# A change to a kernel

A Trainium2 kernel in Tile. Each change is traced through the code before it is run; then its result is given, and at the end why.

## The inputs

From the reference program:

~~~python
D_MODEL = 2048
BATCH = 1
SEQ = 256
DEPTH = 1
GDN_HEADS = D_MODEL // 256
GDN_HEAD_DIM = 128
GDN_WIDTH = GDN_HEADS * GDN_HEAD_DIM
CONV_WIDTH = 4
CHUNK = 64
DSA_HEADS = D_MODEL // 256
DSA_HEAD_DIM = 128
DSA_WIDTH = DSA_HEADS * DSA_HEAD_DIM
IDX_HEADS = D_MODEL // 256
IDX_HEAD_DIM = 64
TOPK_MAX = 256
Q_BLOCK = 128
REL_BUCKETS = 32
REL_MAX_DIST = 128
D_FF = -(-8 * D_MODEL // (3 * 256)) * 256
DEEPNORM_ALPHA = (2 * DEPTH) ** 0.25
DEEPNORM_BETA = (8 * DEPTH) ** -0.25
LN_EPS = 1e-5
RMS_EPS = 1e-6
SPLIT_SIZES = (
    3 * GDN_WIDTH,
    GDN_HEADS,
    GDN_HEADS,
    GDN_WIDTH,
    DSA_WIDTH, DSA_WIDTH, DSA_WIDTH,
    IDX_HEADS * IDX_HEAD_DIM,
    IDX_HEAD_DIM,
    IDX_HEADS,
    D_MODEL,
    D_MODEL,
)
D_IN = sum(SPLIT_SIZES)
kernel_name = 'hybrid_gdn_dsa_deepnorm_block'
_drawn_inputs = setup_inputs
def setup_inputs(seed: int = 0) -> dict:
    key = jax.random.key(seed)
    ks = jax.random.split(key, 16)
    f32 = jnp.float32
    def nrm(k, shape, scale):
        return jax.random.normal(k, shape, f32) * scale
    x = nrm(ks[0], (BATCH, SEQ, D_MODEL), 1.0)
    rel_bias = nrm(ks[1], (REL_BUCKETS, DSA_HEADS), 0.5)
    w_in = nrm(ks[2], (DEPTH, D_MODEL, D_IN), D_MODEL ** -0.5)
    conv_w = nrm(ks[3], (DEPTH, CONV_WIDTH, 3 * GDN_WIDTH), CONV_WIDTH ** -0.5)
    a_log = jnp.log(jax.random.uniform(ks[4], (DEPTH, GDN_HEADS), f32, 1.0, 16.0))
    dt = jnp.exp(jax.random.uniform(ks[5], (DEPTH, GDN_HEADS), f32, math.log(1e-3), math.log(1e-1)))
    dt_bias = dt + jnp.log(-jnp.expm1(-dt))
    gdn_norm_w = 1.0 + nrm(ks[6], (DEPTH, GDN_HEAD_DIM), 0.02)
    w_branch_a = nrm(ks[7], (DEPTH, GDN_WIDTH, D_MODEL), GDN_WIDTH ** -0.5)
    w_branch_b = nrm(ks[8], (DEPTH, DSA_WIDTH, D_MODEL), DSA_WIDTH ** -0.5)
    w_out = nrm(ks[9], (DEPTH, D_MODEL, D_MODEL), DEEPNORM_BETA * D_MODEL ** -0.5)
    ln1_g = 1.0 + nrm(ks[10], (DEPTH, D_MODEL), 0.02)
    ln1_b = nrm(ks[11], (DEPTH, D_MODEL), 0.02)
    w_ffn_in = nrm(ks[12], (DEPTH, D_MODEL, 2 * D_FF), D_MODEL ** -0.5)
    w_ffn_out = nrm(ks[13], (DEPTH, D_FF, D_MODEL), DEEPNORM_BETA * D_FF ** -0.5)
    ln2_g = 1.0 + nrm(ks[14], (DEPTH, D_MODEL), 0.02)
    ln2_b = nrm(ks[15], (DEPTH, D_MODEL), 0.02)
    return {'x': x, 'rel_bias': rel_bias, 'w_in': w_in, 'conv_w': conv_w, 'a_log': a_log,
            'dt_bias': dt_bias, 'gdn_norm_w': gdn_norm_w, 'w_branch_a': w_branch_a,
            'w_branch_b': w_branch_b, 'w_out': w_out, 'ln1_g': ln1_g, 'ln1_b': ln1_b,
            'w_ffn_in': w_ffn_in, 'w_ffn_out': w_ffn_out, 'ln2_g': ln2_g, 'ln2_b': ln2_b}
def setup_inputs(seed=0):
    import zlib
    import numpy as np
    out = dict(_drawn_inputs(seed))
    spreads = {}
    factors = {'gdn_norm_w': 23.3,
     'ln1_g': 2.751,
     'ln1_b': 2.789,
     'ln2_g': 21.509,
     'ln2_b': 21.274,
     'rel_bias': 6.121}
    for name, (base, spread) in spreads.items():
        noise = np.random.default_rng([zlib.crc32(name.encode()), seed]).standard_normal(out[name].shape)
        drawn = base * np.exp(spread * noise) if base else spread * noise
        out[name] = __import__('jax').numpy.asarray(drawn.astype(out[name].dtype))
    for name, factor in factors.items():
        out[name] = (out[name] * factor).astype(out[name].dtype)
    return out
~~~

## The kernel

This version passes the check below. Parts that the changes do not touch are left out, as marked.

~~~python
import math
from contextlib import ExitStack
import concourse.bass as bass
import concourse.tile as tile
from concourse import mybir
from concourse._compat import with_exitstack
F32 = mybir.dt.float32
F32R = mybir.dt.float32r
U32 = mybir.dt.uint32
AF = mybir.ActivationFunctionType
OP = mybir.AluOpType
AX = mybir.AxisListType
PSUM = bass.MemoryType.PSUM
DRAM = bass.MemoryType.DRAM
P = 128
S = 256
D = 2048
KT = D // P
H = 8
NTB = S // P
D_FF = 5632
FT = D_FF // P
ALPHA = 2.0 ** 0.25
LN_EPS = 1e-5
RMS_EPS = 1e-6
HD_SCALE = 128 ** -0.5
BIG = 1e30
TAKEN = -3e38
TOPK = 64
LEAD = 70
LN1_AHEAD = ((20, 20, 20), (38, 32, 22))
X1T_WAIT = ((5, 1, 1, 1), (6, 1, 2, 2))
# ... lines 33 to 42 stand in the diff
OUT_AT = (8, 9, 10)
LN2_LOAD = (5, 7, 9, 11)
FETCH = (6, 8, 11, 14, 15, 18)
HELD = 4
N_WARM = 9
C_ID, C_TRI, C_ONE, C_M1, C_M2, C_M3, C_LV, C_SH = 0, 128, 256, 384, 512, 640, 768, 960
C_N = 1088
@with_exitstack
def block_kernel(ctx: ExitStack, tc: tile.TileContext, xT, x, cpack, onehot, relb, convw, alog, dtb, gnw,
                 ws, wws, win, wz, wgt, wba, wbb, woa, wob, wfi, wfg, wfo, ln1g, ln1b, ln2g, ln2b, out):
    nc = tc.nc
    cst = ctx.enter_context(tc.tile_pool(name="cst", bufs=1, side="left"))
    wp = ctx.enter_context(tc.tile_pool(name="wp", bufs=4, side="left"))
    sm = ctx.enter_context(tc.tile_pool(name="sm", bufs=1, side="left"))
    acc = ctx.enter_context(tc.tile_pool(name="acc", bufs=4, space=PSUM))
    aux = ctx.enter_context(tc.tile_pool(name="aux", bufs=4, space=PSUM))
    dr = ctx.enter_context(tc.tile_pool(name="dr", bufs=1, space=DRAM))
    def ps_aux():
        return aux.tile([P, 512], F32, name="aux", tag="aux")
    def ps_acc():
# ... lines 63 to 65 left out
    def chunk(src, pool=None, lead=LEAD):
        n = src.shape[1]
        pool = pool or wp
        with tc.high_priority(offset=lead):
            raw = wp.tile([P, n], F32, name="raw", tag="raw")
            nc.sync.dma_start(raw, src)
            hi = pool.tile([P, n], F32R, name="hi", tag="hi")
            nc.scalar.copy(hi, raw)
            lo = pool.tile([P, n], F32R, name="lo", tag="lo")
            nc.vector.tensor_sub(lo, raw, hi.bitcast(F32))
        return hi, lo
# ... lines 77 to 79 left out
    def start(gen, at_once=False):
        chains.append([gen, clock[0] + (next(gen) if at_once else 0)])
# ... lines 82 to 96 left out
    def event(name):
        done[name] = clock[0]
# ... lines 99 to 101 left out
    def ws_mm(pss, hi, lo, k0, kn, rh, rl, ncol):
        per = hi.shape[1] // (ncol * P)
        hv = hi.rearrange("p (k c) -> p k c", k=per)
        lv = lo.rearrange("p (k c) -> p k c", k=per)
        for kk in range(per):
            k = k0 + kk
            for c in range(ncol):
                o = pss[c // 2][:, (c % 2) * S:(c % 2 + 1) * S]
# ... lines 110 to 116 left out
    def group_ws(srcs):
        pss = [ps_acc(), ps_acc()]
        for ci, src in enumerate(srcs):
            hi, lo = chunk(src)
            hv = hi.rearrange("p (k c) -> p k c", k=4)
            lv = lo.rearrange("p (k c) -> p k c", k=4)
            for kk in range(4):
# ... lines 124 to 128 left out
                for c in range(2):
                    nc.tensor.matmul(pss[c][:, :S], lv[:, kk, cs[c]], xh[:, k, :], start=False, stop=(k == KT - 1),
# ... lines 131 to 133 left out
    def join(dst, ps):
        t = p1.tile([P, S], F32, name="half2", tag="half2", bufs=2)
        nc.scalar.copy(t, ps[:, S:])
        nc.vector.tensor_add(dst, ps[:, :S], t)
    def xs_mm(ps, hi, lo, ci, n, lh, ll, tb):
        hv = hi.rearrange("p (k c) -> p k c", k=2)
        lv = lo.rearrange("p (k c) -> p k c", k=2)
# ... lines 141 to 147 left out
    def block_xs(srcs, lh, ll, ps=ps_acc):
        pss = [ps(), ps()]
        for ci, src in enumerate(srcs):
            hi, lo = chunk(src)
            for tb in range(NTB):
                xs_mm(pss[tb], hi, lo, ci, len(srcs), lh, ll, tb)
            tick()
        return pss
    def block_xs_stag(srcs, lh, ll, extra, after):
        pss = [ps_acc(), ps_acc()]
        n = len(srcs)
        held = []
        for ci, src in enumerate(srcs):
            hi, lo = chunk(src, extra if n - 8 <= ci < n - 4 else None)
            xs_mm(pss[0], hi, lo, ci, n, lh, ll, 0)
            if ci < n - 8:
                xs_mm(pss[1], hi, lo, ci, n, lh, ll, 1)
            else:
                held.append((ci, hi, lo))
            tick()
        after(0, pss[0])
        for ci, hi, lo in held:
            xs_mm(pss[1], hi, lo, ci, n, lh, ll, 1)
            tick()
        after(1, pss[1])
    def split(hi, lo, src):
        nc.scalar.copy(hi, src)
        nc.vector.tensor_sub(lo, src, hi.bitcast(F32))
    def bc(ap, shape):
        return ap.to_broadcast(shape)
    def mm3(o, sh, sl, hi, lo, first, last):
        nc.tensor.matmul(o, sh, hi, start=first, stop=False)
        nc.tensor.matmul(o, sh, lo, start=False, stop=False)
        nc.tensor.matmul(o, sl, hi, start=False, stop=last)
    def pair_chunks(src, q, pool=None):
        return [chunk(src[2 * q + j], pool) for j in range(2)]
    def plain(bank, cks, sh, sl, q, j, n, tb, last, first=False):
        k = 2 * q + (j + n) % 2
        ts = slice(tb * P, tb * P + P)
        hi, lo = cks[j]
        cs = slice(n * 512, (n + 1) * 512)
        mm3(bank[2 * tb + n], sh[:, k, ts], sl[:, k, ts], hi[:, cs], lo[:, cs], first and j == 0, last and j == 1)
    def plain_pair(bank, src, sh, sl, q, first, last):
        cks = pair_chunks(src, q)
        for j in range(2):
            for n in range(2):
# ... lines 194 to 223 stand in the diff
        mm3(bank[1], *form(3), *b22, False, False)
        mm3(bank[0], sh[:, kb, t0], sl[:, kb, t0], *b21, False, False)
        tick()
        mm3(wbank[3], *form(0), *t1, first, last)
        mm3(wbank[2], *form(2), *t3, first, last)
        mm3(wbank[1], *form(1), *t2, first, last)
        mm3(bank[2], sh[:, kb, t1s], sl[:, kb, t1s], *t4, False, False)
        tick()
    def forms(g, a1, a2, b1, b2):
        nc.vector.tensor_sub(g[0], a2, b2)
# ... lines 234 to 243 left out
    X2 = [xpool.tile([P, KT // 4, 2, S], F32R, name=f"X2_{i}") for i in range(4)]
    XH = [t[:, :, 0] for t in X2]
    XL = [t[:, :, 1] for t in X2]
    class KV:
        def __init__(self, tiles):
            self.t = tiles
# ... lines 250 to 253 left out
    rp = ctx.enter_context(tc.tile_pool(name="rp", bufs=1, side="left", reuse_waits="tile"))
    ph1 = ExitStack()
    p1 = ph1.enter_context(tc.tile_pool(name="p1", bufs=1, side="left"))
    def T(name, shape, dtype=F32, tag=None):
        return p1.tile(shape, dtype, name=name, tag=tag or name)
    s_kT, s_qT = (rp.tile([P, H, S], F32, name=n, tag=f"x1_{tb}") for tb, n in enumerate(("s_kT", "s_qT")))
    s_vT = T("s_vT", [P, H, S])
    s_rv = T("s_rv", [P, NTB, H, P])
    s_mn = T("s_mn", [P, NTB, H, P])
    s_u = T("s_u", [P, NTB * H, P])
    s_t = T("s_t", [P, NTB * H, P])
    s_in = T("s_in", [P, NTB, H, P])
    s_bm = T("s_bm", [P, H, S])
# ... lines 267 to 274 stand in the diff
    alog_t = T("alog", [P, H])
    dtb_t = T("dtb", [P, H])
    cw = T("cw", [P, 24, 4])
    gnw_t = T("gnw", [P, 1])
    oneh = s_e.rearrange("p a h d -> p (a h d)")
    def C(o, n=P, p=P):
        return cp[:p, o - P:o - P + n]
    def t16(name):
        return T(name, [P, NTB, H])
    bidx = [0]
# ... lines 285 to 293 left out
            start(chain(c, group_ws([wws[b, k] for k in range(4)]), ev if c else None, *args))
    def join_chain(c, pss, ev, dst, free=None):
        if free:
            yield free
        for i, ps in enumerate(pss):
            join(dst[:, c + i], ps)
        if ev:
            event(ev)
    def need(*names):
        for n in names:
# ... lines 304 to 311 stand in the diff
    nc.vector.memset(s_bm[:, 0], 0.0)
    a = ps_aux()
    for _ in range(N_WARM):
        nc.tensor.matmul(a[:, :P], s_bm[:, 0, :P], s_bm[:, 0, P:], start=True, stop=True)
    pk = ps_aux()
    pss = [ps_acc(), ps_acc()]
    srcs = w_in_block()
    for i in range(8):
        k0 = 2 * i
        parts = [srcs[i]] if i > 2 else [srcs[i][:, :512], srcs[i][:, 512:]]
        for j, src in enumerate(parts):
            k, n = k0 + j, 2 // len(parts)
# ... lines 324 to 326 left out
            hi, lo = chunk(src, lead=0)
            ws_mm(pss, hi, lo, k0 + j, KT, xh, xl, 4)
        if i % 2:
            ww = slice((i - 1) * 256, (i + 1) * 256)
            nc.sync.dma_start(wsr[:, ww], ws[i // 2])
            split(wsh[:, ww], wsl[:, ww], wsr[:, ww])
            ws_mm([pk], wsh[:, ww], wsl[:, ww], k0 - 2, KT, xh, xl, 1)
        if i == 5:
            nc.sync.dma_start(ident, cpack[:, C_ID:C_ID + P])
            nc.sync.dma_start(cp, cpack[:, P:])
            for dst, src in ((cw, convw), (alog_t, alog), (dtb_t, dtb), (oneh[:32, :384], onehot),
                             (oneh[:32, 384:392], relb), (gnw_t, gnw)):
                nc.sync.dma_start(dst, src)
    smT = T("smT", [P, S])
    nc.scalar.copy(smT, pk[:, :S])
    kiT = T("kiT", [P, S])
    smt = T("smt", [P, NTB, 24])
    tab = T("tab", [H, 384])
    d_tab = dr.tile([16, H, 384], F32, name="d_tab")
    gc, egc, beta = t16("gc"), t16("egc"), t16("beta")
    kd = T("kd", [P, H])
# ... lines 348 to 350 left out
    def rsqrt(dst, src, n):
        nc.gpsimd.tensor_tensor(dst, src, n, op=OP.pow)
    def taps(y, src, c):
        nc.scalar.activation(y, src, AF.Copy, scale=cw[:, c, 3:4])
        for j in (1, 2, 3):
            nc.vector.scalar_tensor_tensor(y[:, j:], src[:, :S - j], cw[:, c, 3 - j:4 - j], y[:, j:],
                                           op0=OP.mult, op1=OP.add)
    def conv_first(dst, pss):
        for i in range(4):
            taps(dst[:, i, :], pss[i // 2][:, (i % 2) * S:(i % 2 + 1) * S], 8 + i)
        nc.scalar.activation(dst[:, 0:4], dst[:, 0:4], AF.Silu)
    def conv_chain(c, pss, ev, dst, c0):
        pres = []
        for ps in pss:
            pre = p1.tile([P, S], F32, name="pre", tag="pre", bufs=2)
# ... lines 366 to 368 left out
        for i, pre in enumerate(pres):
            taps(dst[:, c + i, :], pre, c0 + c + i)
        yield 1
        nc.scalar.activation(dst[:, c:c + 2], dst[:, c:c + 2], AF.Silu)
        if ev:
            event(ev)
    def v4(a):
        return a.rearrange("p (h j) -> p h j", h=4)
    def quad(fn, ps=ps_aux):
# ... lines 378 to 381 left out
    def gates_chain():
        yield 1
        a = ps_aux()
        nc.tensor.matmul(a[:, :S], C(C_SH, P, 64), smT[0:64, :], start=True, stop=True)
        nc.vector.tensor_copy(kiT, a[:, :S])
        a = ps_aux()
        for tb in range(NTB):
            nc.tensor.transpose(a[:, tb * 24:(tb + 1) * 24], smT[64:88, tb * P:(tb + 1) * P], ident[64:88, 64:88])
        nc.vector.tensor_copy(smt.rearrange("p a b -> p (a b)"), a[:, :48])
        a = ps_aux()
        nc.tensor.matmul(a[:H, :384], oneh[:32, 384:392], oneh[:32, :384], start=True, stop=True)
        nc.scalar.copy(tab, a[:H, :384])
        nc.gpsimd.dma_start(d_tab.rearrange("r h x -> h r x"), bc(tab[:, None, :], [H, 16, 384]))
        u = t16("u")
        nc.vector.tensor_add(u, smt[:, :, 8:16], bc(dtb_t[:, None, :], [P, NTB, H]))
# ... lines 397 to 402 left out
        ea = T("ea", [P, H])
        nc.scalar.activation(ea, alog_t, AF.Exp)
        w1 = t16("w1")
        nc.vector.tensor_scalar(w1, eu, 1.0, None, op0=OP.add)
        dl = t16("dl")
        nc.vector.scalar_tensor_tensor(dl, w1, -1.0, eu, op0=OP.add, op1=OP.subtract)
# ... lines 409 to 415 left out
        nc.vector.scalar_tensor_tensor(sp, u, 0.0, lw, op0=OP.max, op1=OP.add)
        g = t16("g")
        nc.vector.scalar_tensor_tensor(g, sp, -1.0, bc(ea[:, None, :], [P, NTB, H]), op0=OP.mult, op1=OP.mult)
        nc.vector.tensor_scalar(eb, eb, 1.0, None, op0=OP.add)
        nc.vector.reciprocal(beta, eb)
        yield 5
        a = ps_aux()
# ... lines 423 to 425 left out
        a = ps_aux()
# ... lines 427 to 430 left out
        for tb in range(NTB):
            s_t4 = s_e[:, tb]
            for hh in range(2):
                hs = slice(hh * 4, hh * 4 + 4)
                a = quad(lambda o, i: nc.tensor.transpose(o, bc(gc[:, tb, hh * 4 + i:hh * 4 + i + 1], [P, P]), ident))
                nc.vector.tensor_tensor(s_t4[:, hs, :], v4(a), bc(gc[:, tb, hs, None], [P, 4, P]), op=OP.subtract)
            nc.vector.tensor_tensor(s_mn[:, tb], bc(C(C_M1)[:, None, :], [P, H, P]), s_t4, op=OP.subtract)
            nc.vector.tensor_tensor(s_in[:, tb], bc(C(C_M2)[:, None, :], [P, H, P]), s_t4, op=OP.add)
            nc.scalar.activation(s_mn[:, tb], s_mn[:, tb], AF.Exp)
            nc.scalar.activation(s_in[:, tb], s_in[:, tb], AF.Exp)
            yield 1
        nc.gpsimd.memset(s_u, 0.0)
        event("decay")
    def sumsq_q(h0):
# ... lines 445 to 447 left out
        for tb in range(NTB):
            a = quad(lambda o, i: nc.tensor.transpose(o, sq[:, i, tb * P:(tb + 1) * P], ident))
            nc.vector.tensor_reduce(ssq[:, tb, h0:h0 + 4, None], v4(a), axis=AX.X, op=OP.add)
# ... lines 451 to 454 left out
    def merge(b):
        n = P // (2 * b)
        hi = (64, P) if n == 1 else (0, P)
        w = 64 if n == 1 else 96
        uv = s_u.rearrange("p t (n two b) -> p t n two b", two=2, b=b)
        if n == 1:
            mp, up = mnv[:, :, 0:64], s_u[:, :, 0:64]
        else:
            mp = s_sq.rearrange("p (t c) -> p t c", c=64)
            up = s_e.rearrange("p a h d -> p (a h d)")[:, 0:1024].rearrange("p (t c) -> p t c", c=64)
            nc.scalar.copy(up.rearrange("p t (n b) -> p t n b", n=n), uv[:, :, :, 0, :])
        for q in range(2):
            a = ps_aux()
            for i in range(8):
                t = q * 8 + i
                nc.tensor.matmul(a[0:64, i * 64:(i + 1) * 64], mp[hi[0]:hi[1], t, :], uv[hi[0]:hi[1], t, :, 1, :],
                                 start=True, stop=True)
            dst = s_ak[0:64, q * 512:(q + 1) * 512]
            if q % 2:
                nc.vector.tensor_copy(dst, a[0:64])
            else:
                nc.scalar.copy(dst, a[0:64])
                yield 1
        for q in range(4):
            a = ps_aux()
            for i in range(4):
                nc.tensor.transpose(a[0:64, i * w:(i + 1) * w], up[0:w, q * 4 + i, :], ident[0:w, 0:w])
            dst = s_t[0:64, q * 4:q * 4 + 4, 0:w]
            src = a[0:64, 0:4 * w].rearrange("p (t d) -> p t d", t=4)
            if q % 2:
                nc.vector.tensor_copy(dst, src)
# ... lines 486 to 490 left out
        for q in range(2):
# ... lines 492 to 496 left out
            dst = uv[0:w, q * 8:q * 8 + 8, :, 1, :]
# ... lines 498 to 503 left out
    def key_chain():
# ... lines 505 to 508 left out
        for tb in range(NTB):
            for hh in range(2):
# ... lines 511 to 514 left out
                hs = slice(hh * 4, hh * 4 + 4)
# ... lines 516 to 519 left out
                nc.vector.tensor_scalar(ssk[:, tb, hs], ssk[:, tb, hs], RMS_EPS, None, op0=OP.add)
                nc.vector.reciprocal(rk2[:, tb, hs], ssk[:, tb, hs])
                nc.vector.scalar_tensor_tensor(nb[:, tb, hs], rk2[:, tb, hs], -1.0, beta[:, tb, hs],
# ... lines 523 to 529 left out
        nc.scalar.copy(s_sq.rearrange("p (t n b) -> p t n b", n=2, b=32),
                       mnv.rearrange("p t (n two b) -> p t n two b", two=2, b=32)[:, :, :, 0, :])
        nc.vector.tensor_mul(nbe, nb, egc)
        nc.gpsimd.tensor_mul(rkb, rk, beta)
        sef = s_e.rearrange("p a h d -> p (a h d)")
# ... lines 535 to 545 left out
        for i in range(1, 32):
            m, j = (i + 1) // 2, i + i % 2
            nc.vector.tensor_tensor(td[:, :m, :j], xd[:, :m, :j], bc(md[:, i:i + 1, :j], [P, m, j]), op=OP.mult)
            nc.vector.tensor_reduce(xd[:, :m, i:i + 1], td[:, :m, :j], axis=AX.X, op=OP.add)
# ... lines 550 to 552 left out
        for h in range(2):
            nc.scalar.dma_start(d_x.rearrange("b t (m two) j -> two (b t) m j", two=2)[h], xd[h * 64:h * 64 + 64])
        yield 2
        for b in range(4):
            nc.scalar.dma_start(s_u[b * 32:(b + 1) * 32, :, b * 32:(b + 1) * 32], d_x[b].rearrange("t c j -> c t j"))
        yield INV_WAIT
        yield "qc1s"
        yield from merge(32)
        yield from merge(64)
        event("inv")
    def query_chain():
        yield "qc0"
        yield 3
        yield from sumsq_q(0)
        yield "qc1"
        yield 3
        yield from sumsq_q(4)
        event("qc1s")
        nc.vector.tensor_scalar(ssq, ssq, RMS_EPS, None, op0=OP.add)
# ... lines 572 to 575 left out
        for tb in range(NTB):
            for hh in range(2):
# ... lines 578 to 580 left out
                iv = s_in[:, tb, hh * 4:hh * 4 + 4]
                nc.vector.tensor_mul(iv, v4(a), iv)
                yield 1
        event("intra")
    vn = s_e
# ... lines 586 to 594 left out
    def value_chain():
        for h0, ev in ((0, "vc0"), (4, "vc1")):
            yield ev
            yield VT_WAIT
            for tb in range(NTB):
                a = quad(lambda o, i: nc.tensor.transpose(o, s_vT[:, h0 + i, tb * P:(tb + 1) * P], ident))
                nc.vector.tensor_mul(s_rv[:, tb, h0:h0 + 4], v4(a), bc(rkb[:, tb, h0:h0 + 4, None], [P, 4, P]))
        event("vt")
# ... lines 603 to 605 left out
        for a, hs in heads4(lambda o, h: nc.tensor.transpose(o, s_kT[:, h, 0:P], ident)):
            nc.vector.tensor_mul(kdec[:, hs], a, bc(kd[:, hs, None], [P, 4, P]))
        for a, hs in heads4(lambda o, h: mm1(o, s_u[:, h, :], s_rv[:, 0, h, :])):
            nc.scalar.copy(vn[:, 0, hs], a)
        yield 2
        for a, hs in heads4(lambda o, h: mm1(o, kdec[:, h, :], vn[:, 0, h, :])):
            nc.scalar.copy(st[:, hs], a)
        yield 1
        for a, hs in heads4(lambda o, h: mm1(o, s_in[:, 0, h, :], vn[:, 0, h, :])):
            nc.scalar.copy(so[:, 0, hs], a)
        yield 1
        for a, hs in heads4(lambda o, h: mm1(o, s_kT[:, h, P:], st[:, h, :])):
            for i in range(4):
                h = hs.start + i
                nc.vector.scalar_tensor_tensor(s_rv[:, 1, h], a[:, i], nbe[:, 1, h:h + 1], s_rv[:, 1, h],
                                               op0=OP.mult, op1=OP.add)
        yield 1
        for a, hs in heads4(lambda o, h: mm1(o, s_qT[:, h, P:], st[:, h, :])):
            nc.vector.tensor_mul(so[:, 1, hs], a, bc(egc[:, 1, hs, None], [P, 4, P]))
        yield 1
        for a, hs in heads4(lambda o, h: mm1(o, s_u[:, H + h, :], s_rv[:, 1, h, :])):
            nc.scalar.copy(vn[:, 1, hs], a)
        event("v1")
        yield 2
        for a, hs in heads4(lambda o, h: mm1(o, s_in[:, 1, h, :], vn[:, 1, h, :])):
            nc.vector.tensor_add(so[:, 1, hs], a, so[:, 1, hs])
        for tb in range(NTB):
            sqo = vn[:, tb]
            nc.scalar.activation(sqo, so[:, tb], AF.Square)
            nc.vector.tensor_reduce(fo[:, tb, :, None], sqo, axis=AX.X, op=OP.add)
        nc.vector.scalar_tensor_tensor(fo, fo, 1.0 / P, rq2, op0=OP.mult, op1=OP.mult)
        nc.vector.tensor_scalar(fo, fo, RMS_EPS, None, op0=OP.add)
        rsqrt(fo, fo, half)
        nc.gpsimd.tensor_mul(fo, fo, rq)
        event("o")
    qiT = s_bm[:, 0:4]
    am = {}
    def index_chain():
        yield "qi"
        yield 1
        for tb in range(NTB):
            ns = P * (tb + 1)
            nh = 512 // ns
            sc = T(f"sc{tb}", [P, ns])
            for g0 in range(0, H, 2 * nh):
                pair = [ps_aux(), ps_aux()]
# ... lines 652 to 656 left out
                for odd in range(2):
                    rel = p1.tile([P, 512], F32, name="rel", tag="rel", bufs=2)
                    nc.scalar.activation(rel, pair[odd], AF.Relu)
                    for i in range(nh):
# ... lines 661 to 665 left out
                        else:
                            nc.vector.scalar_tensor_tensor(sc, r, wcol, sc, op0=OP.mult, op1=OP.add)
                yield 2
            nc.vector.tensor_add(sc[:, ns - P:], sc[:, ns - P:], C(C_M3))
            wk = T(f"wk{tb}", [P, ns])
            m8 = T(f"m8{tb}", [P, 8])
# ... lines 672 to 676 left out
            nc.vector.tensor_scalar(wk, wk, 0.5 * TAKEN, -BIG, op0=OP.is_gt, op1=OP.mult)
            nc.vector.tensor_add(wk[:, ns - P:], wk[:, ns - P:], C(C_M3))
            am[tb] = wk
        for b in range(8):
            nc.gpsimd.dma_start(s_bm[b * 16:(b + 1) * 16],
                                bass.AP(tensor=d_tab.tensor, offset=d_tab.offset + 127 - 16 * b,
                                        ap=[[H * 384 - 1, 16], [384, H], [1, S]]))
        event("mask")
    qbT = s_vT
    vb = s_u.rearrange("p (a h) d -> p a (h d)", a=NTB)
# ... lines 687 to 692 stand in the diff
        yield "o"
        yield 1
        for tb in range(NTB):
            ns = P * (tb + 1)
            nh = 512 // ns
            L = lg[tb]
            nc.gpsimd.tensor_tensor(L, s_bm[:, :, S - ns:], bc(am[tb][:, None, :], [P, H, ns]), op=OP.add)
            for g0 in range(0, H, nh):
                a = ps_aux()
                for i in range(nh):
# ... lines 703 to 705 left out
                nc.vector.scalar_tensor_tensor(lv, a.rearrange("p (h t) -> p h t", h=nh), HD_SCALE, lv,
                                               op0=OP.mult, op1=OP.add)
                if g0 + nh == 4:
                    yield 1
            mx = T(f"mx{tb}", [P, H])
            nc.vector.tensor_reduce(mx[:, :, None], L, axis=AX.X, op=OP.max, negate=True)
            sume = T(f"sume{tb}", [P, H])
# ... lines 713 to 718 left out
        event("lg")
        yield 4
        for a, hs in heads4(lambda o, h: nc.tensor.transpose(o, lg[0][:, h, :], ident)):
            nc.scalar.copy(pt0[:, hs], a)
        yield 1
        for q in range(4):
            a = quad(lambda o, i: nc.tensor.transpose(o, lg[1][:, q * 2 + i // 2, (i % 2) * P:(i % 2 + 1) * P], ident))
            dst = pt1[:, q * 4:q * 4 + 4].rearrange("p h d -> p (h d)")
            if q % 2:
                nc.vector.tensor_copy(dst, a)
            else:
                nc.scalar.copy(dst, a)
# ... lines 731 to 737 stand in the diff
                    h = hh * 4 + i
                    for kb in range(tb + 1):
                        nc.tensor.matmul(o, vb[:, kb, h * P:(h + 1) * P], pt0[:, h] if tb == 0 else pt1[:, h * 2 + kb],
                                         start=(kb == 0), stop=(kb == tb))
                a = quad(pv)
                hs = slice(hh * 4, hh * 4 + 4)
                split(oh_[:, hs, tb * P:(tb + 1) * P], ol_[:, hs, tb * P:(tb + 1) * P], v4(a))
            yield 1
        event("ob")
    zt = s_rv.rearrange("p a h d -> p a (h d)")
    def out_gate_chain():
        yield "z"
        nc.scalar.activation(s_rv, s_rv, AF.Silu)
        for tb in range(NTB):
            for h in range(H):
                nc.vector.scalar_tensor_tensor(so[:, tb, h], so[:, tb, h], fo[:, tb, h:h + 1], s_rv[:, tb, h],
                                               op0=OP.mult, op1=OP.mult)
# ... lines 755 to 764 stand in the diff
        event("oa")
    for ch in (gates_chain, key_chain, query_chain, value_chain, index_chain, attend_chain, out_gate_chain):
        start(ch())
    conv_first(s_kT, pss)
    event("kc0")
    for dst, h0, c0, ev in ((s_kT, 4, 12, "kc1"), (s_qT, 0, 0, "qc0"), (s_qT, 4, 4, "qc1"),
                            (s_vT, 0, 16, "vc0"), (s_vT, 4, 20, "vc1")):
        groups(conv_chain, ev, dst[:, h0:h0 + 4], c0)
    groups(join_chain, "qi", qiT)
    def token_block(dst, j, *free):
        pss = block_xs(w_in_block(), xh, xl)
        need(*free)
        for tb, ps in enumerate(pss):
            nc.scalar.copy(dst[:, tb, j * 512:(j + 1) * 512], ps)
    groups(join_chain, None, qbT[:, :4], "vt")
    groups(join_chain, None, qbT[:, 4:])
# ... lines 781 to 806 stand in the diff
        ks = slice(2 * q % 4, 2 * q % 4 + 2)
        nc.vector.tensor_add(x32, XH[q // 2][:, ks].bitcast(F32), XL[q // 2][:, ks].bitcast(F32))
        forms([g[:, j] for j in range(4)], x32[:, 0, :P], x32[:, 0, P:], x32[:, 1, :P], x32[:, 1, P:])
        split(*dst, g)
    def sums_chain(v, wbank):
        p1_, n6, n7, n5 = wbank
        nc.scalar.copy(v[0], p1_)
        nc.scalar.copy(v[2], n6)
        nc.vector.tensor_sub(v[2], v[2], p1_)
        nc.vector.tensor_add(v[1], n5, v[2])
# ... lines 817 to 825 stand in the diff
                at[q]()
            if q in sevens:
# ... lines 828 to 853 stand in the diff
        a = quad(lambda o, i: nc.tensor.transpose(o, src[tb][:, (j * 4 + i) * P:(j * 4 + i + 1) * P], ident))
        split(XH[j][:, :, tb * P:(tb + 1) * P], XL[j][:, :, tb * P:(tb + 1) * P], v4(a))
    def merged_chain(j):
        yield 1 if j < 3 else 2
        for tb in range(NTB):
            with tc.high_priority(offset=LEAD):
                transposed_split(ga, j, tb)
            yield 1
        if 2 * j in OQ:
# ... lines 863 to 895 stand in the diff
                nc.vector.tensor_add(gv, gv, gb[tb][:, js])
        start(merged_chain(j))
    x1 = [None, None]
    stats = {}
    def out_block(tb, g, n):
        j = 2 * g + n
        return x1[tb][:, j * 512:(j + 1) * 512]
    def seven_chain(g, wbank, m):
        p1_, n6, n7, n5 = wbank
        v11, v12, v21, v22 = (out_block(tb, g, n) for tb in range(NTB) for n in range(2))
        def scaled(v, other, op=OP.add):
            nc.vector.scalar_tensor_tensor(v, v, ALPHA, other, op0=OP.mult, op1=op)
        nc.scalar.copy(m, n6)
# ... lines 909 to 917 left out
        scaled(v21, m, OP.subtract)
# ... lines 919 to 925 left out
    def load_x():
        for tb in range(NTB):
            x1[tb] = rp.tile([P, D], F32, name=f"x1_{tb}", tag=f"x1_{tb}")
            nc.gpsimd.dma_start(x1[tb], x[:, tb, :])
    bank = x_group(woa, OQ, ps_acc, ps_aux, gates_form, home,
                   lambda wbank: seven_chain(0, wbank, mnv.rearrange("p t d -> p (t d)")[:, 1024:1536]), {2: load_x})
    finish()
    for tb in range(NTB):
        for n in range(2):
            add_out(tb, 0, n, bank[2 * tb + n])
    ph1.close()
    d_x1 = dr.tile([NTB, P, D], F32, name="d_x1")
# ... lines 938 to 940 left out
    def h_tile(pool, i):
        hH[i], hL[i] = (pool.tile([P, 4, S], F32R, name=f"{hl}{i}", tag=f"{hl}{i}") for hl in ("hH", "hL"))
    d_h = dr.tile([FT // 4, 2, P, 1024], F32, name="d_h")
    def passing():
        return [hp_.tile([P, 4, S], F32R, name="pass", tag=f"{hl}0") for hl in ("hH", "hL")]
    def put_out(i, hl):
        for j, t in enumerate(hl):
# ... lines 948 to 959 left out
    def ln_load(pool, gsrc, bsrc):
        gt = pool.tile([P, D], F32, name="lng")
        bt = pool.tile([P, D], F32, name="lnb")
        nc.gpsimd.dma_start(gt, bass.AP(tensor=gsrc.tensor, offset=gsrc.offset, ap=[[0, P], [1, D]]))
        nc.gpsimd.dma_start(bt, bass.AP(tensor=bsrc.tensor, offset=bsrc.offset, ap=[[0, P], [1, D]]))
        return gt, bt
    def add_res(tb, j, ps):
        v = x1[tb][:, j * 512:(j + 1) * 512]
        nc.vector.scalar_tensor_tensor(v, v, ALPHA, ps, op0=OP.mult, op1=OP.add)
        nc.vector.bn_stats(stats[tb][:, j, :], v)
    def ln(tb, gt, bt, after, ahead=(0, 0, 0)):
        def first(j):
            v = x1[tb][:, j * 512:(j + 1) * 512]
            nc.vector.scalar_tensor_tensor(v, v, mv[:, 0:1], gt[:, j * 512:(j + 1) * 512],
                                           op0=OP.subtract, op1=OP.mult)
        def second(j):
            v = x1[tb][:, j * 512:(j + 1) * 512]
            nc.vector.scalar_tensor_tensor(v, v, rs, bt[:, j * 512:(j + 1) * 512], op0=OP.mult, op1=OP.add)
            after(j, v)
        with tc.high_priority(offset=ahead[0]):
# ... lines 980 to 982 left out
            nc.vector.tensor_scalar(ve, mv[:, 1:2], LN_EPS, None, op0=OP.add)
            rs = sm.tile([P, 1], F32, name="rs", tag="rs", bufs=2)
            rsqrt(rs, ve, hv)
            first(0)
        with tc.high_priority(offset=ahead[1]):
            second(0)
        with tc.high_priority(offset=ahead[2]):
            for j in (1, 2, 3):
                first(j)
                second(j)
    g1, b1 = ln_load(gp, ln1g, ln1b)
    for tb, ps in enumerate(block_xs([wob[0, i] for i in range(8)], xh, xl, ps_aux)):
        add_res(tb, 2, ps)
    def x1T_chain(tb):
        for j in range(4):
            yield X1T_WAIT[tb][j]
            with tc.high_priority(offset=3 * LEAD):
                transposed_split(x1, j, tb)
        if tb:
            event("x1")
    def wo_last(tb, ps):
        ahead = LN1_AHEAD[tb]
        with tc.high_priority(offset=ahead[0]):
# ... lines 1006 to 1010 left out
    for tag, shape, dtype, n in (("v", [P, 512], F32, 4), ("fg", [P, 2, 4, P], F32, 1),
                                 ("gs", [P, 2, 2, 4, P], F32R, 1)):
        fp.tile(shape, dtype, name=tag, tag=tag, bufs=n)
    def fv():
        return fp.tile([P, 512], F32, name="v", tag="v", bufs=4)
    def gated(tb, ps):
        pv = ps.rearrange("p (f two c) -> p f two c", two=2, c=P)
# ... lines 1018 to 1031 left out
    block_xs_stag([wfi[0, k] for k in range(8)], xh, xl, ex,
                  lambda tb, ps: start(h_chain(0, tb, gated(tb, ps), ps_aux)))
# ... lines 1034 to 1038 left out
    for tag, dtype, i in (("wraw", F32, 7), ("wt", F32, 8), ("thi", F32R, 9), ("tlo", F32R, 10)):
        f_home[tag] = [0, [hp2.tile([P, 1024], dtype, name=f"f_{tag}", tag=f"{hl}{i}") for hl in ("hH", "hL")]]
# ... lines 1041 to 1045 left out
    def f_forms_chain():
        yield "x1"
        for tb in range(NTB):
            yield 2
            nc.sync.dma_start(d_x1[tb], x1[tb])
        t = [rp.tile([P, 2, 2, 4, P], F32R, name="f_form", tag=f"x1_{tb}") for tb in range(NTB)]
        for i, q in enumerate((4, 2, 6)):
            yield 1
            f_form[q] = t[i // 2][:, i % 2, 0], t[i // 2][:, i % 2, 1]
            x_form(q, f_form[q], fv(), fv())
    start(f_forms_chain())
    for tb, ps in enumerate(block_xs([wfi[1, k] for k in range(8)], xh, xl)):
        start(h_chain(1, tb, gated(tb, ps), ps_acc))
    d_g = dr.tile([len(WALL), P, 1024], F32, name="d_g")
    def hidden_chain(i, bank, v, std):
        for tb in range(NTB):
            g, u = v[2 * tb:2 * tb + 2]
            nc.vector.tensor_tensor(g, bank[2 * tb], g, op=OP.subtract if tb else OP.add)
            nc.scalar.activation(g, g, AF.Silu)
            nc.vector.tensor_add(u, bank[2 * tb + 1], u)
        for tb in range(NTB):
# ... lines 1067 to 1072 left out
        with tc.high_priority(offset=LEAD // 2):
            for tb in range(NTB):
                nc.scalar.copy(hq[tb], a[tb])
        at = OUT_AT[i - 1] if i < 3 else i - 3
# ... lines 1077 to 1079 left out
        for tb in range(NTB):
# ... lines 1081 to 1084 left out
        ps = [p for p in (2 * at, 2 * at + 1) if p in WALL]
# ... lines 1086 to 1098 left out
    for i in range(1, NG + 1):
        std, shared = (ps_aux, ps_acc) if i % 2 else (ps_acc, ps_aux)
        sums = []
        def places():
            sums.extend(fv() for _ in range(4))
            return sums
        bank = x_group(wfg[i - 1], FQ[i - 1], std, shared, f_form, fhome, lambda wbank: sums_chain(places(), wbank))
        if i == NG:
            h_tile(hp2, 7)
        start(hidden_chain(i, bank, sums, std), at_once=True)
# ... lines 1109 to 1111 left out
        return wq.tile([P, 1024], F32 if tag in ("wt", "wraw") else F32R, name=tag, tag=tag,
                       bufs=2 if tag in ("wt", "wraw") else 3)
# ... lines 1114 to 1119 left out
    def group(g, ps_std, ps_w, n):
        nonlocal wq, mp_
        bank = [ps_std() for _ in range(4)]
        for q in range(n):
# ... lines 1124 to 1134 left out
            if q == WQ[g][0]:
                wbank = [ps_w() for _ in range(4)]
# ... lines 1137 to 1153 left out
        src = (ln2g, ln2b)[i // 2]
        ln2_t.append(hp_.tile([P, 1024], F32, name=f"ln2_{i}", tag=("hH0", "hL0", "hH1", "hL1")[i]))
        nc.gpsimd.dma_start(ln2_t[i], bass.AP(tensor=src.tensor, offset=src.offset + i % 2 * 1024, ap=[[0, P], [1, 1024]]))
    bank = group(0, ps_aux, ps_acc, FT // 2)
    assert not chains
    for tb in range(NTB):
        for n in range(2):
            add_out(tb, 0, n, bank[2 * tb + n])
    bank = group(1, ps_acc, ps_aux, FT // 2 - HELD)
    wqs.close()
    ex2 = fh.enter_context(tc.tile_pool(name="ex2", bufs=4, side="left", reuse_waits="tile"))
    held = []
# ... lines 1166 to 1193 left out
def _consts():
# ... lines 1195 to 1214 left out
    oh = (np.arange(32)[:, None] == bucket[None, :]).astype(np.float32)
    return c, oh
def _arrays(i):
# ... lines 1218 to 1243 left out
    c, oh = _consts()
# ... lines 1245 to 1260 left out
        "wba": tiled(np.asarray(i["w_branch_a"])[0], 2),
        "wbb": tiled(np.asarray(i["w_branch_b"])[0], 2),
# ... lines 1263 to 1287 left out
~~~

## The check

Each version is built for the chip and then run in the instruction-level simulator with its race detector on. The run must end, and the outputs must be finite and agree with the reference within bounds. A version can fail by a data race, a semaphore race, a deadlock, NaN or inf, wrong values, a read of memory that it has not written, or a refusal by the build. The simulator fills memory that was never written with NaN and refuses most reads of bytes that still belong to an earlier tile. Tile gives a tile its slot at its first write; tiles of one tag take their slots in the order in which the code first writes them, while other ready work may be reordered; a deadlock over slots is found when the kernel is built. The race detector takes semaphore waits and drains, with what follows from them, as order. Queue order serves between TensorE's matmuls and transposes, except in the row-tile case below; on another engine it does not order a compute instruction's write after an earlier compute instruction's read, whatever the distance. It also counts as data races, when nothing orders them, two engines on one PSUM bank and 32-partition quadrant, reads included; two matmuls from different row tiles of one tiling mode into one bank and quadrant; and two Pool instructions in which different Q7 cores both read or both write the same 16 partitions, the cores being counted from each operand's start partition. A wait on an engine's compute instruction covers its earlier compute instructions. Most reads of SBUF or PSUM bytes last written under another tensor's name are refused, padding included.

## Change 1, to the kernel above

~~~diff
--- before.py
+++ after.py
@@ -33,10 +33,10 @@
 INV_WAIT = 6
 VT_WAIT = 6
 WQ = ((3, 5, 7, 9, 10, 12, 13, 16, 17, 19), (3, 5, 7, 8, 10, 12, 13, 16))
-GQ = ((2, 4, 6),) * 2 + ((0, 2, 4, 6),) * 2
-GO = (range(8),) * 2 + ((1, 3, 2, 4, 5, 0, 6, 7), (1, 0, 3, 2, 5, 4, 6, 7))
+GQ = ((2, 4, 6), (2, 4, 6), (0, 2, 4, 6), (2, 4, 6))
+GO = (range(8), range(8), (1, 3, 2, 4, 5, 6, 0, 7), range(8))
 ZQ = (2, 4, 6)
-ZO = (0, 1, 3, 5, 2, 4, 6, 7)
+ZO = (0, 1, 3, 2, 4, 5, 6, 7)
 OQ = (2, 4, 6)
 WALL = sorted({*WQ[0], *WQ[1]})
 FQ = ((4, 6), *[(2, 4, 6)] * 9)
@@ -194,30 +194,55 @@
                 for tb in range(NTB):
                     plain(bank, cks, sh, sl, q, j, n, tb, last, first)
             tick()
-    def seven_pair(bank, wbank, src, sh, sl, q, form, home, first, last):
-        with tc.high_priority(offset=LEAD):
-            ra = home("wraw")
-            nc.sync.dma_start(ra, src[2 * q])
-            rb = wp.tile([P, 1024], F32, name="raw", tag="raw")
-            nc.sync.dma_start(rb, src[2 * q + 1])
+    def hl_parts(v, hi, lo):
+        nc.scalar.copy(hi, v)
+        nc.vector.tensor_sub(lo, v, hi.bitcast(F32))
+        return [(hi[:, i:i + 512], lo[:, i:i + 512]) for i in range(0, v.shape[1], 512)]
+    def sum13(t, ra, rb):
+        nc.vector.tensor_tensor(t.rearrange("p (a n) -> p a n", a=2), ra.rearrange("p (a n) -> p a n", a=2),
+                                bc(rb[:, None, 512:], [P, 2, 512]), op=OP.add)
+    def sum24(t, t13, ra, rb):
+        nc.vector.tensor_add(t[:, :512], t13[:, :512], ra[:, 512:])
+        nc.vector.tensor_add(t[:, 512:], t[:, :512], rb[:, :512])
+    def early_sums(src, q, home, ready):
+        ra, rb = home("wraw"), home("wraw")
+        nc.sync.dma_start(ra, src[2 * q])
+        nc.sync.dma_start(rb, src[2 * q + 1])
+        yield 2
+        t13, t24 = home("wt"), home("wt")
+        sum13(t13, ra, rb)
+        yield 1
+        sum24(t24, t13, ra, rb)
+        yield 1
+        t1, t3 = hl_parts(t13, home("thi"), home("tlo"))
+        yield 1
+        t2, t4 = hl_parts(t24, home("thi"), home("tlo"))
+        ready[q] = t1, t2, t3, t4
+    def seven_pair(bank, wbank, src, sh, sl, q, form, home, first, last, ready={}):
+        if q in ready:
+            t1, t2, t3, t4 = ready.pop(q)
+            (hi, lo), (hi1, lo1) = chunk(src[2 * q]), chunk(src[2 * q + 1][:, :512])
+            b11, b22 = ((hi[:, i:i + 512], lo[:, i:i + 512]) for i in (0, 512))
+            b21 = hi1, lo1
             form = form(q)
-            def parts(v, hi, lo):
-                nc.scalar.copy(hi, v)
-                nc.vector.tensor_sub(lo, v, hi.bitcast(F32))
-                return [(hi[:, i:i + 512], lo[:, i:i + 512]) for i in range(0, v.shape[1], 512)]
-            def chunk_parts(v):
-                n = v.shape[1]
-                return parts(v, *(wp.tile([P, n], F32R, name=t, tag=t) for t in ("hi", "lo")))
-            b11, b22 = chunk_parts(ra)
-            b21, = chunk_parts(rb[:, :512])
-            t13 = home("wt")
-            nc.vector.tensor_tensor(t13.rearrange("p (a n) -> p a n", a=2), ra.rearrange("p (a n) -> p a n", a=2),
-                                    bc(rb[:, None, 512:], [P, 2, 512]), op=OP.add)
-            t24 = home("wt")
-            nc.vector.tensor_add(t24[:, :512], t13[:, :512], ra[:, 512:])
-            nc.vector.tensor_add(t24[:, 512:], t24[:, :512], rb[:, :512])
-            t1, t3 = parts(t13, home("thi"), home("tlo"))
-            t2, t4 = parts(t24, home("thi"), home("tlo"))
+        else:
+            with tc.high_priority(offset=LEAD):
+                ra = home("wraw")
+                nc.sync.dma_start(ra, src[2 * q])
+                rb = wp.tile([P, 1024], F32, name="raw", tag="raw")
+                nc.sync.dma_start(rb, src[2 * q + 1])
+                form = form(q)
+                def chunk_parts(v):
+                    n = v.shape[1]
+                    return hl_parts(v, *(wp.tile([P, n], F32R, name=t, tag=t) for t in ("hi", "lo")))
+                b11, b22 = chunk_parts(ra)
+                b21, = chunk_parts(rb[:, :512])
+                t13 = home("wt")
+                sum13(t13, ra, rb)
+                t24 = home("wt")
+                sum24(t24, t13, ra, rb)
+                t1, t3 = hl_parts(t13, home("thi"), home("tlo"))
+                t2, t4 = hl_parts(t24, home("thi"), home("tlo"))
         ka, kb = 2 * q, 2 * q + 1
         t0, t1s = slice(0, P), slice(P, S)
         mm3(wbank[0], sh[:, ka, t0], sl[:, ka, t0], *b11, first, last)
@@ -267,8 +292,7 @@
     s_e = T("s_e", [P, 2, H, P])
     s_ak = T("s_ak", [P, 1024])
     s_sq = T("s_sq", [P, 1024])
-    oh_ = T("oh_", [P, H, S], F32R)
-    ol_ = T("ol_", [P, H, S], F32R)
+    first_ = [T(n, [P, H * S], F32R, tag=t) for n, t in (("wsh", "oh_"), ("wsl", "ol_"))]
     mnv = s_mn.rearrange("p a h d -> p (a h) d")
     kbv = s_t.rearrange("p (h t) d -> p h (t d)", h=H)
     cp = T("cp", [P, C_N - P])
@@ -304,8 +328,7 @@
             assert n in done, n
     xraw = [s_vT, s_rv.rearrange("p a h d -> p (a h) d").rearrange("p (k two) d -> p k (two d)", two=2)]
     wsr = s_mn.rearrange("p a h d -> p (a h d)")
-    wsh = oh_.rearrange("p h t -> p (h t)")
-    wsl = ol_.rearrange("p h t -> p (h t)")
+    wsh, wsl = first_
     warm = sm.tile([P, 1], F32, name="warm")
     nc.vector.memset(warm, 0.0)
     nc.scalar.copy(warm, warm)
@@ -687,6 +710,7 @@
     pt0 = s_e[:, 1]
     pt1 = s_in.rearrange("p a h d -> p (a h) d")
     lg = {0: s_e[:, 0], 1: s_bm}
+    out_hl = []
     def attend_chain():
         yield "kb"
         yield "mask"
@@ -731,7 +755,9 @@
             if q == 1:
                 yield 1
         yield "vb"
-        yield 2
+        yield 1
+        out_hl.extend(T(n, [P, H, S], F32R) for n in ("oh_", "ol_"))
+        oh_, ol_ = out_hl
         for tb in range(NTB):
             for hh in range(2):
                 def pv(o, i):
@@ -755,10 +781,10 @@
                 if h % 4 == 3:
                     yield 2
         yield "bb"
-        yield 2
+        yield 1
         for tb in range(NTB):
             for a, hs in heads4(lambda o, h: nc.tensor.transpose(o, so[:, tb, h, :], ident)):
-                oh, ol = (t[:, hs, tb * P:(tb + 1) * P] for t in (oh_, ol_))
+                oh, ol = (t[:, hs, tb * P:(tb + 1) * P] for t in out_hl)
                 nc.scalar.activation(oh, a, AF.Copy, scale=gnw_t[:, 0:1])
                 nc.vector.scalar_tensor_tensor(ol, a, gnw_t[:, 0:1], oh.bitcast(F32), op0=OP.mult, op1=OP.subtract)
             yield 1
@@ -781,26 +807,52 @@
     groups(join_chain, None, kbv[:, :4], "inv")
     groups(join_chain, "kb", kbv[:, 4:], "inv")
     gates_home, gates_form = {}, {}
-    def rows_buffers():
-        for tag, dtype, old in (("wraw", F32, "s_vT"), ("wt", F32, "s_t")):
-            gates_home[tag] = [0, T("z_" + tag, [P, 2, 1024], dtype, tag=old)]
-        for i, tag in enumerate(("thi", "tlo")):
-            gates_home[tag] = [0, rp.tile([P, 2, 1024], F32R, name="z_" + tag, tag=f"x1_{i}")]
+    def halves(*tiles):
+        return [0, [t[:, i] for t in tiles for i in range(2)]]
+    def two(name, dtype, old):
+        return T(name, [P, 2, 1024], dtype, tag=old)
+    def z_chain():
+        yield "v1"
+        yield 1
+        t0 = [rp.tile([P, 2, 1024], F32R, name=f"z_t{i}", tag=f"x1_{i}") for i in range(2)]
+        wt = two("z_wt", F32, "ol_")
+        gates_home.update(wraw=halves(two("z_wraw", F32, "oh_")), wt=halves(wt), thi=halves(t0[0]), tlo=halves(t0[1]))
         for q, old in ((4, "s_ak"), (6, "s_sq")):
             t = T(f"g_form{q}", [P, 2, 4, P], F32R, tag=old)
             gates_form[q] = t[:, 0], t[:, 1]
         gates_form[2] = [p1.tile([P, 4, P], F32R, name="g_form2", tag="rel", bufs=2) for _ in range(2)]
+        yield from early_sums(wz, ZQ[0], home, z_ready)
+        yield 1
+        x_form(ZQ[0], gates_form[ZQ[0]], wt[:, 0, :512], wt[:, 0, 512:])
+        yield "lg"
+        t1 = two("z_t2", F32R, "s_vT"), two("z_t3", F32R, "s_t")
+        for tag, *t in zip(("thi", "tlo"), t0, t1):
+            gates_home[tag] = halves(*t)
+            gates_home[tag][0] = 2
+        yield from early_sums(wz, ZQ[1], home, z_ready)
+        for q in ZQ[1:]:
+            yield 1
+            x_form(q, gates_form[q], wt[:, 0, :512], wt[:, 0, 512:])
+        event("zready")
     def gates_buffers():
-        for tag, dtype, old in (("wraw", F32, "s_e"), ("wt", F32, "s_bm"), ("thi", F32R, "s_in"), ("tlo", F32R, "s_u")):
-            gates_home[tag] = [0, T("g_" + tag, [P, 2, 1024], dtype, tag=old)]
+        for tag, old in (("wraw", "s_e"), ("wt", "s_bm")):
+            gates_home[tag] = halves(two("g_" + tag, F32, old))
+        for i, (tag, old) in enumerate((("thi", "s_in"), ("tlo", "s_u"))):
+            t = rp.tile([P, 2, 1024], F32R, name="g2_" + tag, tag=f"x1_{i}")
+            gates_home[tag] = halves(two("g_" + tag, F32R, old), t)
     def home(tag):
         e = gates_home[tag]
         e[0] += 1
-        return e[1][:, e[0] % 2]
-    def forms_chain(qs, room):
+        return e[1][(e[0] - 1) % len(e[1])]
+    def late_form(q):
+        t = T(f"g_form{q}", [P, 2, 4, P], F32R, tag="s_rv")
+        gates_form[q] = t[:, 0], t[:, 1]
+        room = gates_home["wt"][1][0]
+        x_form(q, gates_form[q], room[:, :512], room[:, 512:])
+    def ga_chain(src, qs):
         for q in qs:
-            yield 1
-            x_form(q, gates_form[q], room[:, :512], room[:, 512:])
+            yield from early_sums(src, q, home, ga_ready)
+        event("gaready")
     def x_form(q, dst, x32, g):
         x32 = x32.rearrange("p (k t) -> p k t", k=2)
         g = g.rearrange("p (i t) -> p i t", i=4)
@@ -817,9 +869,8 @@
         yield 1
         nc.vector.tensor_add(v[2], v[2], n7)
         nc.vector.tensor_add(v[3], n5, v[2])
-    def x_group(src, sevens, std, shared, form_of, home, sums, at={}, order=range(KT // 2)):
+    def x_group(src, sevens, std, shared, form_of, home, sums, at={}, order=range(KT // 2), ready={}):
         bank = [std() for _ in range(4)]
-        bank[1], bank[2] = bank[2], bank[1]
         sevens = [q for q in order if q in sevens]
         for q in order:
             if q in at:
@@ -828,26 +879,32 @@
                 if q == sevens[0]:
                     wbank = [shared() for _ in range(4)]
                 seven_pair(bank, wbank, src, xh, xl, q, lambda q: lambda f: [t[:, f] for t in form_of[q]], home,
-                           q == sevens[0], q == sevens[-1])
+                           q == sevens[0], q == sevens[-1], ready)
                 if q == sevens[-1]:
                     start(sums(wbank))
             else:
                 plain_pair(bank, src, xh, xl, q, q == order[0], q == order[-1])
         return bank
+    def z_group():
+        v = [zt[:, tb, n * 512:(n + 1) * 512] for tb in range(NTB) for n in range(2)]
+        bank = x_group(wz, ZQ, ps_acc, ps_aux, gates_form, home, lambda wbank: sums_chain(v, wbank),
+                       {ZQ[0]: lambda: need("ob", "zready")}, ZO, z_ready)
+        for j in range(4):
+            nc.vector.tensor_tensor(v[j], bank[j], v[j], op=OP.subtract if j == 2 else OP.add)
     def gate_group(dst, i):
         c0 = i % 2 * 1024
-        v = [dst[tb][:, c0 + n * 512:c0 + n * 512 + 512] for tb in range(NTB) for n in range(2)]
+        v = []
+        def places():
+            d = dst()
+            v.extend(d[tb][:, c0 + n * 512:c0 + n * 512 + 512] for tb in range(NTB) for n in range(2))
+            return v
         std, shared = (ps_aux, ps_acc) if i in (0, 3) else (ps_acc, ps_aux)
-        bank = x_group(wgt[i], GQ[i], std, shared, gates_form, home, lambda wbank: sums_chain(v, wbank), order=GO[i])
+        at = {GO[i][2]: lambda: need("oa", "gaready")} if i == 2 else {}
+        bank = x_group(wgt[i], GQ[i], std, shared, gates_form, home, lambda wbank: sums_chain(places(), wbank), at,
+                       GO[i], ga_ready if i == 2 else {})
         for j in range(4):
             nc.vector.tensor_tensor(v[j], bank[j], v[j], op=OP.subtract if j == 2 else OP.add)
             nc.scalar.activation(v[j], v[j], AF.Sigmoid)
-    def z_group():
-        v = [zt[:, tb, n * 512:(n + 1) * 512] for tb in range(NTB) for n in range(2)]
-        bank = x_group(wz, ZQ, ps_acc, ps_aux, gates_form, home, lambda wbank: sums_chain(v, wbank),
-                       {ZQ[0]: lambda: need("ob")}, ZO)
-        for j in range(4):
-            nc.vector.tensor_tensor(v[j], bank[j], v[j], op=OP.subtract if j == 2 else OP.add)
     def rows(t):
         return t.rearrange("p h t -> p (h t)")
     def transposed_split(src, j, tb):
@@ -863,33 +920,45 @@
             yield 1
             room = s_mn.rearrange("p a h d -> p (a h d)")
             x_form(2 * j, gates_form[2 * j], room[:, :512], room[:, 512:1024])
+    g_rows = {}
+    def gb_rows():
+        if "b" not in g_rows:
+            g_rows["b"] = [T(f"gb{tb}", [P, D], tag=t) for tb, t in enumerate(("s_vT", "s_t"))]
+        return g_rows["b"]
+    def ga_rows():
+        if "a" not in g_rows:
+            for tag in ("thi", "tlo"):
+                gates_home[tag] = [0, gates_home[tag][1][:2]]
+            g_rows["a"] = [rp.tile([P, D], F32, name=f"ga{tb}", tag=f"x1_{tb}") for tb in range(NTB)]
+        return g_rows["a"]
+    z_ready, ga_ready = {}, {}
+    start(z_chain())
     token_block(vb, 0, "v1")
     token_block(vb, 1)
     event("vb")
     need("lg", "o", "mask")
-    rows_buffers()
-    start(forms_chain(ZQ, gates_home["wt"][1][:, 0]))
     z_group()
     event("z")
-    gb = [T(f"gb{tb}", [P, D], tag=t) for tb, t in enumerate(("s_vT", "s_t"))]
     gates_buffers()
     for i in range(2):
-        gate_group(gb, i)
-    ga = [rp.tile([P, D], F32, name=f"ga{tb}", tag=f"x1_{tb}") for tb in range(NTB)]
-    late = T("g_form0", [P, 2, 4, P], F32R, tag="s_rv")
-    gates_form[0] = late[:, 0], late[:, 1]
-    start(forms_chain((0,), gates_home["wt"][1][:, 0]))
+        gate_group(gb_rows, i)
+    gb = gb_rows()
+    for tag in ("thi", "tlo"):
+        gates_home[tag][0] = 0
+    late_form(0)
+    start(ga_chain(wgt[2], (2, 4)))
     for j in range(4):
         js = slice(j * 512, (j + 1) * 512)
-        for tb, ps in enumerate(block_xs([wbb[j, k] for k in range(4)], oh_, ol_, ps_acc if j == 2 else ps_aux)):
+        for tb, ps in enumerate(block_xs([wbb[j, k] for k in range(4)], *out_hl, ps_acc if j == 2 else ps_aux)):
             nc.vector.tensor_mul(gb[tb][:, js], ps, gb[tb][:, js])
     event("bb")
     for i in range(2):
-        gate_group(ga, 2 + i)
+        gate_group(ga_rows, 2 + i)
+    ga = ga_rows()
     need("oa")
     for j in range(4):
         js = slice(j * 512, (j + 1) * 512)
-        for tb, ps in enumerate(block_xs([wba[j, k] for k in range(4)], oh_, ol_, ps_aux if j == 3 else ps_acc)):
+        for tb, ps in enumerate(block_xs([wba[j, k] for k in range(4)], *out_hl, ps_aux if j == 3 else ps_acc)):
             gv = ga[tb][:, js]
             with tc.high_priority(offset=LEAD if j == 3 else 0):
                 nc.vector.tensor_mul(gv, ps, gv)
~~~

### Trace

**Step 1. The hunks in order.**
- Constants: `GQ`, `GO`, `ZO` change. `ZQ` stays (2, 4, 6), and `ZO` is now (0, 1, 3, 2, 4, 5, 6, 7).
- `seven_pair`: split into helpers, plus a new `ready` path. `early_sums` is new and uses `home("wraw")` twice, `home("wt")` twice, and `thi`/`tlo` twice each.
- `oh_`/`ol_`: the early tiles become `wsh`/`wsl` under the tags `oh_`/`ol_`.
- `attend_chain`: allocates new `oh_`, `ol_` after "vb" and one tick. `out_gate_chain` reads `out_hl` and waits one tick less.
- `rows_buffers` and `forms_chain` are replaced by `z_chain`, which puts `z_wraw` in tag `oh_`, `z_wt` in tag `ol_`, and `thi`/`tlo` in `x1_0`/`x1_1`, later also `s_vT`/`s_t`.
- `gates_buffers`, `home`, `late_form` and `ga_chain` change; `home` now starts at index 0.
- `x_group`: the bank swap is dropped and `ready` is passed. `gate_group` takes lazy places.
- Driver: `gb_rows`/`ga_rows` are lazy, `start(z_chain())` comes before the two token blocks, and the branch products use `*out_hl`.

**Step 2. Orders and bank swap.** For `i == 2` the order is (1, 3, 2, 4, 5, 6, 0, 7), with all of 0..7 present once. The last entry is 7, outside `GQ[2]`, so the plain pair with `q == order[-1]` closes the accumulation. In `ZO` likewise the first is 0 and the last 7. The removed swap only renamed which of four fresh PSUM tiles held bank 1 and bank 2. `plain` indexes `bank[2 * tb + n]` and `v[j]` lines up with `bank[j]` either way. The values are unaffected.

**Step 3. The `ready` path's arithmetic.** Is `t24` the same? `sum13` writes `t13 = ra + rb[512:]` on both halves. `sum24` gives `t[:512] = t13[:512] + ra[512:]` and `t[512:] = t[:512] + rb[:512]`, the removed formulas exactly. In the ready path `b11, b22` are the halves of `chunk(src[2q])` and `b21` is the first half of the second chunk, as in the old split. The values match. All operands are SBUF tiles on ScalarE and VectorE, which is legal.

**Step 4. Rotation of `thi`/`tlo` in `z_chain`.** The first `early_sums` (q=2) takes entries 0 and 1 of the `x1_*` tiles. Then `gates_home[tag] = halves(*t)` has four entries and the counter is set to 2, so q=4 takes 2 and 3. In `z_group`, q=6 takes 0 and 1 after q=2 was consumed in code order. No live data is overwritten unordered, since Tile tracks these tiles. The old contents of `x1_0`/`x1_1`, `s_kT` and `s_qT`, are last read in the printed value chain before `event("v1")`, and `z_chain` begins with `yield "v1"`.

**Step 5. Who uses `z_wraw` and `z_wt`, and until when?** They are made by `wraw=halves(two("z_wraw", F32, "oh_")), wt=halves(wt)` with `wt = two("z_wt", F32, "ol_")`. `p1` has `bufs=1`, so each tag is one slot of 8 KiB per partition: [P, 2, 1024] fp32 for these and [P, 8, 256] for `oh_`. The accessors are:
- `early_sums(wz, 2)`: both halves.
- `x_form(2, …)`: `wt[:, 0]`.
- `early_sums(wz, 4)`: both halves.
- `x_form` for 4 and 6.

Is that all? `z_ready` gets keys `ZQ[0]=2` and `ZQ[1]=4` only. In `z_group`, q=6 meets `if q in ready` as false and takes the else branch: `ra = home("wraw")`, `t13 = home("wt")`, `t24 = home("wt")`. `gates_home["wraw"]` is rebound only by `gates_buffers()`, which is called after `z_group()`. So q=6 loads into `z_wraw` (counter 4, returns entry 0) and sums into `z_wt`.

**Step 6. When is `oh_` first written?** After `event("vb")` and one tick, `attend_chain` runs `out_hl.extend(T(n, [P, H, S], F32R) for n in ("oh_", "ol_"))`. Its `split(oh_[...], ol_[...], v4(a))` runs for tb 0 and 1 and hh 0 and 1. `z_group` then demands, at q=2, `need("ob", "zready")`. The order is 0, 1, 3, 2, so all four splits are traced before q=2 and thus before q=6. In code order tag `oh_` sees `wsh`, `z_wraw`, `oh_`, while `z_wraw` still has accessors at q=6, after `oh_`'s first write.

**Step 7. Can the scheduler bring q=6's accesses forward?** `oh_` gets the slot only when `z_wraw` is released, and that needs all its accessors, the last being q=6's `chunk_parts(ra)` and `sum13`/`sum24`. They have no data dependence on `oh_`, and `with tc.high_priority(offset=LEAD)` encourages early work, so the question is whether something else ties them.

`chunk_parts(ra)` writes a `wp` tile of tag `hi`, four slots, first written in code order. The `hi` tiles in `z_group` are q0:2, q1:2, q3:2, q2:2 (via `chunk`), q4:2, q5:2, then q6. Four slots hold q2's two and q4's two at the most advanced point. q5's tiles need q2's matmuls done, and q6's need q4's.

q2's matmuls write `wbank[0]` and so on, `wbank = [shared() for _ in range(4)]` with `shared = ps_aux`: all four `aux` slots.

**Step 8. Who holds the `aux` slots?** `a = quad(pv)` uses `ps=ps_aux` by default. There are two per tb, four in all, each released only when its `split` has read it. The first `split` writes `oh_` and waits for the slot. All four pv tiles come before q2's `wbank` in the order of the tag, and none can be released. Even the first held pv tile is enough, since `wbank` needs four slots and the pool has four.

**Step 9. The cycle closed.** split of pv → slot `oh_` → release of `z_wraw` → q6's `scalar.copy` into `hi` → slots freed by q2's and q4's matmuls → `wbank` in `aux` → release of pv's tiles → split of pv. The same cycle goes through `ol_` and `z_wt`. None of these edges is a priority, so a change of priority does not break it.

**Step 10. Could the premise be wrong?** `T` passes `tag=tag or name`, so `T("oh_", …)` has tag `oh_`, the same as `z_wraw`. No printed `bufs` raises the count. `need` asserts only event names and passes. The premise stands.

**Step 11. Remaining places, briefly.** `z_t2`/`z_t3` replace `s_vT`/`s_t` after "lg", when `qbT` and `kbv` have served their printed readers. The lazy `gb_rows` takes those tags at the first `sums`, after z's q=4 and q=6. `gates_buffers` puts `g2_*` in `x1_*`, and `ga_rows` cuts the list to its first two entries before `ga` takes `x1_*`. `late_form(0)` takes `s_rv`, while `out_gate_chain` reads `s_rv` earlier in the chain's order after "z"; whether its reads are all traced first depends on ticks, and `zt` is consumed well before that. Nothing here is met before the build's cycle.

**Step 12. Weighing.** The certain fault is the slot cycle of tags `oh_`/`ol_`: z's third seven-pair still uses buffers whose slots the attention output must take before that pair. The scheduler should find it while building, before any race or value could show. The forecast is a deadlock.

Verdict before the run: it deadlocks (chance of passing: 6 in 100).

### Result

The version deadlocked.

~~~text
DeadlockException: Deadlock detected!
Tile oh__3713 (needed by I-3720, InstTensorCopy from kernel.py::174) is waiting for a slot of tag 'oh_' (without tag= or offset=, a tile's tag is its name) of pool 'p1' (bufs=1); all of that tag's slots are held by z_wraw_3300.
Tile aux_3806 (needed by I-3822, InstMatmult from kernel.py::179) is waiting for a slot of tag 'aux' (without tag= or offset=, a tile's tag is its name) of pool 'aux' (bufs=4); all of that tag's slots are held by aux_3715, aux_3722, aux_3748, aux_3759.
Tile hi_3878 (needed by I-3879, InstTensorCopy from kernel.py::73) is waiting for a slot of tag 'hi' (without tag= or offset=, a tile's tag is its name) of pool 'wp' (bufs=4); all of that tag's slots are held by hi_3812, hi_3818, hi_3845, hi_3851.
Tile raw_3957 (needed by I-3958, InstDMACopy from kernel.py::71) is waiting for a slot of tag 'raw' (without tag= or offset=, a tile's tag is its name) of pool 'wp' (bufs=4); all of that tag's slots are held by raw_3876, raw_3882, raw_3913, raw_3951.
If the tiles on a line above must be live at the same time, raise bufs= for their tag or give some of them another tag.
  line 1353, in kernel: with _tile.TileContext(nc) as tc:
~~~

## Trying a fix

Steps 5 to 9 found it: z_wraw_3300 holds tag 'oh_' for pair 6, so oh__3713 waits, the four 'aux' holders stay, and wbank's aux_3806 and hi_3878 queue behind. Pair 6 needs rooms already dead at "ob": s_e and s_bm, for z_wt in 'ol_' too.

~~~diff
--- before.py
+++ after.py
@@ -835,7 +835,9 @@
             x_form(q, gates_form[q], wt[:, 0, :512], wt[:, 0, 512:])
         event("zready")
-    def gates_buffers():
+    def late_rooms():
+        need("ob", "zready")
         for tag, old in (("wraw", "s_e"), ("wt", "s_bm")):
             gates_home[tag] = halves(two("g_" + tag, F32, old))
+    def gates_buffers():
         for i, (tag, old) in enumerate((("thi", "s_in"), ("tlo", "s_u"))):
             t = rp.tile([P, 2, 1024], F32R, name="g2_" + tag, tag=f"x1_{i}")
@@ -889,5 +891,5 @@
         v = [zt[:, tb, n * 512:(n + 1) * 512] for tb in range(NTB) for n in range(2)]
         bank = x_group(wz, ZQ, ps_acc, ps_aux, gates_form, home, lambda wbank: sums_chain(v, wbank),
-                       {ZQ[0]: lambda: need("ob", "zready")}, ZO, z_ready)
+                       {ZQ[0]: late_rooms}, ZO, z_ready)
         for j in range(4):
             nc.vector.tensor_tensor(v[j], bank[j], v[j], op=OP.subtract if j == 2 else OP.add)
~~~

z_wraw and z_wt then end with z_chain's early sums and forms, which need none of the attention output, so both slots come free. Pair 6 takes s_e and s_bm after pt0 and lg[1] have had their last traced readers. Slot sizes and ticks stay the same, so the asserts still hold. The risk is a later fault that the deadlock hid, such as a left-out reader or a race around the new early sums. Chance of passing: 82 in 100.

The patched version passed the check.

The run confirms that the cycle is gone and that the build, the races and the values hold with `late_rooms`; the patched version was not run on a chip. The patch is a cure: pair 6 no longer touches `z_wraw` or `z_wt`, and the early sums stay. It gives up some freedom: pair 6's load into `s_e` and its sums into `s_bm` must wait for the attention's last readers there. The rooms for `wraw` and for `wt` were moved in one run, so neither move is proven alone.

## Why change 1 failed

A tag's slot passes on only when every accessor of the old tile is done; the rule comes from the message and Tile's slot rule. Before the change, `oh_` and `ol_` each kept one tile from `wsh` and `wsl` on, and z's scratch stood in `s_vT` and `s_t`, so the attention's `split` never waited for a later pair of z.

On a chip. The build stops while the instructions are being ordered, so no program exists and nothing reaches a chip.

The trace in hindsight. The forecast was right. Step 5 decided it, by finding that q=6 misses `ready` and returns to `z_wraw`; steps 7 and 8 hold as well.

Step 9 is false in "The same cycle goes through `ol_` and `z_wt`". The last readers of `z_wt` at q=6 are `hl_parts(t13, ...)` and `hl_parts(t24, ...)`. They write entries 0 and 1 of `thi` and `tlo`, which q=2's matmuls still read, and need no `hi` slot. `z_wt` is held too, but by another edge.

The result confirms step 10's single slot. Step 11 rested partly on unseen tick counts for `s_rv`. The patched version keeps those lines and passed, so no fault showed there.

To carry over. When a scratch tile borrows the tag of a one-slot tile that is written later, list every accessor that the code writes for the scratch, including pairs that miss the new early path, and look for any that come after the next owner's first write. Such an accessor deadlocks the build only if it waits, directly or through other instructions, on that write. So follow what the write releases, here the `aux` slots, and see whether the accessor needs it.
